# A change to a kernel

A Trainium2 kernel in raw Bass. Each change is traced through the code before it is run; then its result is given, and at the end why.

## The inputs

From the reference program:

~~~python
D_MODEL = 1024
BATCH = 1
SEQ = 2048
DEPTH = 1
CTX_LEN = 256
GRID_W = 64
F32 = jnp.float32
EPS = 1e-6
N_MOD = 6
D_MIX = D_MODEL
D_LRU = D_MIX // 2
LRU_BLOCKS = 8
LRU_BLOCK_DIM = D_LRU // LRU_BLOCKS
CONV_W = 4
LRU_C = 8.0
D_RET = D_MIX - D_LRU
RET_HEADS = 4
RET_HEAD_DIM = D_RET // RET_HEADS
RET_CHUNK = 128
ROPE_BASE = 10000.0
N_EXPERTS = 64
TOP_K = 6
N_GROUPS = 8
TOP_GROUPS = 4
D_EXPERT = D_MODEL // 4
D_SHARED = D_EXPERT
ROUTE_SCALE = 2.5
MOE_BLOCK = 128
kernel_name = "hybrid_lru_retention_moe_dit_block"
_drawn_inputs = setup_inputs
def setup_inputs(seed: int = 0) -> dict:
    key = jax.random.key(seed)
    ks = jax.random.split(key, 28)
    def nrm(k, shape, scale):
        return jax.random.normal(k, shape, F32) * scale
    u = jax.random.uniform(ks[15], (DEPTH, 2, D_LRU), F32, minval=0.9, maxval=0.999)
    s = u ** (1.0 / LRU_C)
    return {
        'x': nrm(ks[0], (BATCH, SEQ, D_MODEL), 1.0),
        'c': nrm(ks[1], (BATCH, D_MODEL), 1.0),
        'ctx': nrm(ks[2], (BATCH, CTX_LEN, D_MODEL), 1.0),
        'c_ctx': nrm(ks[3], (D_MODEL,), 1.0),
        'w_mod': nrm(ks[4], (DEPTH, D_MODEL, N_MOD * D_MODEL), D_MODEL ** -0.5),
        'b_mod': nrm(ks[5], (DEPTH, N_MOD * D_MODEL), 0.01),
        'norm_mix': 1.0 + nrm(ks[6], (DEPTH, D_MODEL), 0.01),
        'norm_ffn': 1.0 + nrm(ks[7], (DEPTH, D_MODEL), 0.01),
        'w_in': nrm(ks[8], (DEPTH, D_MODEL, 2 * D_LRU + 4 * D_RET), D_MODEL ** -0.5),
        'conv_w': nrm(ks[9], (DEPTH, CONV_W, D_LRU), CONV_W ** -0.5),
        'conv_b': nrm(ks[10], (DEPTH, D_LRU), 0.01),
        'lru_w_rec': nrm(ks[11], (DEPTH, 2, LRU_BLOCKS, LRU_BLOCK_DIM, LRU_BLOCK_DIM), LRU_BLOCK_DIM ** -0.5),
        'lru_b_rec': nrm(ks[12], (DEPTH, 2, D_LRU), 0.01),
        'lru_w_in': nrm(ks[13], (DEPTH, 2, LRU_BLOCKS, LRU_BLOCK_DIM, LRU_BLOCK_DIM), LRU_BLOCK_DIM ** -0.5),
        'lru_b_in': nrm(ks[14], (DEPTH, 2, D_LRU), 0.01),
        'lru_lambda': jnp.log(s) - jnp.log1p(-s),
        'w_out': nrm(ks[16], (DEPTH, D_MIX, D_MODEL), D_MIX ** -0.5),
        'w_router': nrm(ks[17], (DEPTH, D_MODEL, N_EXPERTS), D_MODEL ** -0.5),
        'b_router': nrm(ks[18], (DEPTH, N_EXPERTS), 0.01),
        'w_exp_gate': nrm(ks[19], (DEPTH, N_EXPERTS, D_MODEL, D_EXPERT), D_MODEL ** -0.5),
        'w_exp_up': nrm(ks[20], (DEPTH, N_EXPERTS, D_MODEL, D_EXPERT), D_MODEL ** -0.5),
        'w_exp_down': nrm(ks[21], (DEPTH, N_EXPERTS, D_EXPERT, D_MODEL), D_EXPERT ** -0.5),
        'w_sh_gate': nrm(ks[22], (DEPTH, D_MODEL, D_SHARED), D_MODEL ** -0.5),
        'w_sh_up': nrm(ks[23], (DEPTH, D_MODEL, D_SHARED), D_MODEL ** -0.5),
        'w_sh_down': nrm(ks[24], (DEPTH, D_SHARED, D_MODEL), D_SHARED ** -0.5),
        'norm_final': 1.0 + nrm(ks[25], (D_MODEL,), 0.01),
    }
def setup_inputs(seed=0):
    import zlib
    import numpy as np
    out = dict(_drawn_inputs(seed))
    spreads = {}
    factors = {'lru_b_rec': 6.16, 'lru_b_in': 4.414, 'norm_final': 5.312}
    for name, (base, spread) in spreads.items():
        noise = np.random.default_rng([zlib.crc32(name.encode()), seed]).standard_normal(out[name].shape)
        drawn = base * np.exp(spread * noise) if base else spread * noise
        out[name] = __import__('jax').numpy.asarray(drawn.astype(out[name].dtype))
    for name, factor in factors.items():
        out[name] = (out[name] * factor).astype(out[name].dtype)
    return out
~~~

## The kernel

This version passes the check below. Parts that the changes do not touch are left out, as marked.

~~~python
from contextlib import ExitStack
import numpy as np
import concourse.bass as bass
from concourse import mybir
F32 = mybir.dt.float32
F32R = mybir.dt.float32r
I32 = mybir.dt.int32
U32 = mybir.dt.uint32
ALU = mybir.AluOpType
ACT = mybir.ActivationFunctionType
AX = mybir.AxisListType
P = 128
D = 1024
KC = D // P
SEQ = 2048
CTX = 256
NT = SEQ // P
NC = CTX // P
GT = 4
NG = NT // GT
HEADS = 4
DH = 128
HD = HEADS * DH
D_LRU = 512
NCT = D_LRU // P
# ... lines 26 to 29 left out
D_EXP = 256
EPS = 1e-6
ROUTE_SCALE = 2.5
# ... lines 33 to 40 left out
    def __init__(self, eng, sem, base=0):
        self.eng, self.sem, self.base, self.n = eng, sem, base, 0
    def of(self, instruction, next_apart=False):
        self.n += 1
        instruction.then_inc(self.sem, 1)
        self.eng.wait_ge(self.sem, self.base + self.n)
        if next_apart:
            self.eng.nop(nofuse=True)
def wait_apart(eng, semaphore, value):
    if not isinstance(value, int) or value > 0:
        eng.wait_ge(semaphore, value)
        eng.nop(nofuse=True)
def clear(nc, semaphores):
    with nc.Block() as block:
        @block.gpsimd
        def _(pool):
# ... lines 57 to 73 left out
def places(steps, held):
    last = [-1] * len(held)
    count = [0] * len(held)
    at, loads = [], {}
    for s, (_, _, tile) in enumerate(steps):
# ... lines 79 to 89 left out
def front(nc, for_dma, io, mod_d, hx_d, xa_d, ga_d, kr_d, rec_d, yl_d, h2_d, sum_d, list_d, sf, ident):
    N_HEAD, N_REST = 4, 8
    HALF = KC // 2
# ... lines 93 to 96 left out
    before = [0] + [NCT + i * 2 * NCT for i in range(NG)]
# ... lines 98 to 102 left out
        first = sum(turns[i][:c])
        return range(first, first + turns[i][c]) if i + 1 < n_groups else range(0)
    def summed(i, c):
        first = 0 if i == 0 else (i - 1) * sum(sums) + sum(sums[:c])
# ... lines 107 to 110 left out
    def loads(i, j):
# ... lines 112 to 114 left out
    S = passes()
# ... lines 116 to 135 left out
    def stored_out(s):
        p, n, _ = S[s]
# ... lines 138 to 140 left out
    with ExitStack() as ctx:
        def sb(name, shape, dt=F32, held_by=ctx):
            return held_by.enter_context(nc.sbuf_tensor(name, shape, dt))
        def sem(name):
            return ctx.enter_context(nc.semaphore(name))
        def dma_sem(name):
            return for_dma.enter_context(nc.semaphore(name))
# ... lines 148 to 151 left out
        with ExitStack() as first:
# ... lines 153 to 166 left out
            scale = sb("scale", [P, KC, 2], held_by=first)
# ... lines 168 to 214 left out
        x_loaded = [[dma_sem(f"x_loaded{p}{j}") for j in range(GT)] for p in range(2)]
        tanh_done, silu_own, silu_done, mm_done = sem("tanh_done"), sem("silu_own"), sem("silu_done"), sem("mm_done")
        row_done, col_done = sem("row_done"), sem("col_done")
        scale_own, scale_done, consts_set = sem("scale_own"), sem("scale_done"), sem("consts_set")
        sq_done, rstd_own, rstd_done, z_done, t_done = (sem(n) for n in "sq_done rstd_own rstd_done z_done t_done".split())
# ... lines 220 to 239 left out
        sf_done, sbd_done, state_done, zeroed = sem("sf_done"), sem("sbd_done"), sem("state_done"), sem("sb_zeroed")
# ... lines 241 to 243 left out
        a_done, tl_done, a2_done, s2_done, beta_done = (sem(n) for n in "a_done tl_done a2_done s2_done beta_done".split())
# ... lines 245 to 262 left out
        def o_free(eng, s):
            if s >= 2:
                p, n, _ = S[s - 2]
# ... lines 266 to 276 left out
        def _(sp):
# ... lines 278 to 320 left out
            def store_y(c):
                sp.wait_ge(y_done, c + 1)
                dst = yl_d.rearrange("m p (c t) -> c p m t", c=NCT)[c]
                sp.dma_start(dst, yg[:].rearrange("p (m t) -> p m t", t=P)).then_inc(y_stored, 16)
            for i, c in steps():
# ... lines 326 to 336 left out
                if c < tiles[i]:
                    sp.wait_ge(lo_done, (i + 1) * KC)
                    dst = hx_d[first_tile[i] + c].rearrange("p a n -> p (a n)")
# ... lines 340 to 428 left out
        def _(pool):
# ... lines 430 to 440 left out
            def load_rest(q):
# ... lines 442 to 445 left out
                src = io["w_mod_rest"][q // 2, :, q % 2 * HALF * 512:(q % 2 + 1) * HALF * 512]
# ... lines 447 to 529 left out
        def _(act):
# ... lines 531 to 589 left out
            def gate_tanh(i, ns):
                c, d = i // 2, i % 2
                for n in ns:
# ... lines 593 to 600 left out
                    act.activation((tr, ti)[n % 2][:, lo:hi], ps_g[:, k % 4, 0:hi - lo], ACT.Tanh,
                                   bias=hbias[:, c, d, n % 2:n % 2 + 1], scale=0.5).then_inc(gt_done, 1)
# ... lines 603 to 654 left out
        def _(dve):
# ... lines 656 to 739 left out
            def row(b):
# ... lines 741 to 857 left out
            for s, (p, n, tile) in enumerate(S):
                if s == 1:
                    settled(dve)
                if p in (0, 2):
# ... lines 862 to 868 left out
                    else:
                        dve.wait_ge(rope_loaded[x % 2], (x // 2 + 1) * 16)
                        done = kr_done if p == 0 else qr_done
# ... lines 872 to 896 left out
        def _(pe):
# ... lines 898 to 963 left out
            def free(s):
                if s < 2:
                    pe.wait_ge(ga_done, n_ga(n_groups - 1, chunks[NG] - 2 + s) + 1)
                else:
                    p, n, _ = S[s - 2]
# ... lines 969 to 1014 left out
            for s, (p, n, tile) in enumerate(S):
# ... lines 1016 to 1022 left out
                if unit(s, 0) is not None:
                    gates(unit(s, 0), range(0, GATES // 2))
# ... lines 1025 to 1031 stand in the diff
        def sem(name):
            return ctx.enter_context(nc.semaphore(name))
        self.br = sb("b_router_s", [P, N_EXP])
# ... lines 1035 to 1039 left out
        self.th = sb("tanh_s", [P, N_EXP])
        self.s = sb("s_r", [P, N_EXP])
        self.sbias = sb("s_biased", [P, N_EXP])
# ... lines 1043 to 1048 left out
        self.gm = sb("group_mask", [P, N_GROUPS])
        self.gb = sb("group_low", [P, N_GROUPS])
# ... lines 1051 to 1053 left out
        self.sel = sb("sel", [P, TOP_K])
        self.ssum = sb("sel_sum", [P, 1])
        self.slot = sb("slot_f", [P, TOP_K])
# ... lines 1057 to 1069 stand in the diff
        eng.wait_ge(semaphore, value)
def half(n, par):
# ... lines 1072 to 1080 stand in the diff
    tops.of(dve.tensor_tensor(R.gs[:], R.gt[:, :, 0], R.gt[:, :, 1], ALU.add), next_apart=True)
    tops.of(dve.max(R.m8[:], R.gs[:]), next_apart=True)
    tops.of(dve.max_index(R.i8[:], R.m8[:], R.gs[:]))
    tops.of(dve.tensor_copy(R.f8[:], R.i8[:]))
    four = [P, N_GROUPS, TOP_GROUPS]
# ... lines 1086 to 1096 stand in the diff
    each = [P, TOP_K, N_EXP]
    tops.of(dve.tensor_tensor(R.eq6[:, b], R.iota[:, None, :].broadcast_to(each),
                              R.f8[:, 0:TOP_K, None].broadcast_to(each), ALU.is_equal))
    wait_over_zero(dve, R.rank_done, t)
    dve.tensor_reduce(R.chosen[:], R.eq6[:, b].rearrange("p j e -> p e j"), AX.X, ALU.add).then_inc(R.chosen_done, 1)
    tops.of(dve.tensor_tensor(R.prod[:], R.eq6[:, b], R.s[:, None, :].broadcast_to(each), ALU.mult))
# ... lines 1103 to 1111 stand in the diff
    for i in range(2):
        last = pe.matmul(ps[:, i * N_EXP:(i + 1) * N_EXP], R.order[:, i], R.chosen[:], start=True, stop=True)
    last.then_inc(R.rank_done, 1)
def place(dve, R, t, b, ps):
    slots = Count(dve, R.slot_own, t * 3)
    dve.wait_ge(R.rank_done, t + 1)
# ... lines 1118 to 1133 left out
def mixer_out(nc, for_dma, io, mod_d, hx_d, rec_d, yl_d, h2_d, h2t_d, sum_d, list_d, sf, ident, R, pre, pre_loaded):
    with ExitStack() as ctx:
        def sb(name, shape, dt=F32):
            return ctx.enter_context(nc.sbuf_tensor(name, shape, dt))
        semaphores = []
        def sem(name, held_by=ctx):
            semaphores.append(held_by.enter_context(nc.semaphore(name)))
            return semaphores[-1]
        def dma_sem(name):
            return sem(name, for_dma)
        wo = [sb("w_out_hi", [P, KC, D]), sb("w_out_lo", [P, KC, D])]
        wr = sb("w_router_s", [P, KC, N_EXP])
        dmat = sb("dmat_s", [P, HD])
        xi = sb("xi_s", [P, 2, HD])
        gc = sb("gc_m", [P, HEADS])
        g1 = sb("g1_row", [P, D])
# ... lines 1150 to 1155 stand in the diff
        yl = [sb("yl_hi", [P, 2, NCT * P]), sb("yl_lo", [P, 2, NCT * P])]
        q_t = sb("q_t", [P, HD])
        qf_t = sb("qf_t", [P, HD])
        qb_t = sb("qb_t", [P, HD])
        at = sb("scores_t", [P, HD])
        sfs = sb("sf_m", [P, 2, HD])
        sfd = sb("sf_decayed", [P, HD])
# ... lines 1163 to 1167 left out
        x1 = sb("x1", [P, 2, D])
# ... lines 1169 to 1176 left out
        ps_u = ctx.enter_context(nc.psum_tensor("ps_u", [P, 2, 512], F32))
        ps_t = ctx.enter_context(nc.psum_tensor("ps_tr", [P, 2, 512], F32))
        ps_q = ctx.enter_context(nc.psum_tensor("ps_qt", [P, 512], F32))
        ps_y = ctx.enter_context(nc.psum_tensor("ps_yt", [P, 512], F32))
        c_loaded = dma_sem("m_c_loaded")
        wo_loaded = [dma_sem(f"wo_loaded{k}") for k in range(4)]
        rec_loaded = [dma_sem("rec_loaded0"), dma_sem("rec_loaded1")]
# ... lines 1184 to 1201 stand in the diff
            for n in range(-1, 5):
                step(n, n % 2)
# ... lines 1204 to 1208 left out
        def wo_raw(k):
            return (x1, h2)[k % 4 // 2][:, k % 2]
        def on(n, lag):
            return not isinstance(n, int) or 0 <= n - lag < NT
        def wait(eng, semaphore, value):
            if not isinstance(value, int) or value > 0:
                eng.wait_ge(semaphore, value)
        def row(t):
            return bass.ds(t, 1)
        @block.sync
        def _(sp):
            def step(n, par):
                if on(n, -1):
                    wait_apart(sp, o_done, n)
                    wait_apart(sp, y_done, n)
                    if not isinstance(n, int) or n >= 1:
                        wait_apart(sp, sf_done, n + 1)
                    src = rec_d[row(n + 1)].rearrange("a p n -> (a p) n")
                    sp.dma_start(rec[:, 1 - par], src).then_inc(rec_loaded[1 - par], 16)
                if on(n, 2):
                    sp.wait_ge(h2_done, n - 1)
                    sp.dma_start(h2_d[bass.ds((n - 2) * P, P)], h2[:, par]).then_inc(h2_stored[par], 16)
                    sp.wait_ge(ht_copied, (n - 1) * 2)
# ... lines 1232 to 1245 stand in the diff
                             (R.order[:].rearrange("p d n -> p (d n)"), io["order"]), (R.iota[:], io["iota"]),
                             (R.kcol[:], io["kcol"]), (R.token[:], io["token"]), (R.carry[:], io["list_base"]),
# ... lines 1248 to 1257 stand in the diff
            step(0, 0)
            for k in range(4, KC):
                sp.wait_ge(wo_lo, k - 3)
                sp.dma_start(wo_raw(k), io["w_out"][:, k]).then_inc(wo_loaded[k - 4], 16)
            for n in range(1, 3):
                step(n, n % 2)
            sp.dma_start(pre[:].rearrange("p a (c n) -> p (a c) n", n=512),
                         io["experts"][0, 0:8].rearrange("c p n -> p c n")).then_inc(pre_loaded, 16)
# ... lines 1266 to 1272 left out
                sp.wait_ge(h2_stored[b], 16 * NT // 2)
                sp.wait_ge(x1_stored[b], 16 * NT // 2)
# ... lines 1275 to 1282 stand in the diff
                    wait(pool, o_done, n)
                    pool.tensor_tensor(qb_t[:], q_t[:], xi[:, 1], ALU.mult).then_inc(qb_done, 1)
                    wait(pool, sf_done, n + 1)
# ... lines 1286 to 1291 stand in the diff
                    t = n - 2
                    wait(pool, h2s_done, t - 1)
                    wait_apart(pool, sqx_done, t + 1)
                    pool.tensor_scalar(rstd[:, par:par + 1], ssq[:, par:par + 1], 1.0 / D, EPS,
                                       ALU.mult, ALU.add).then_inc(rstd_own, 1)
                    pool.wait_ge(rstd_own, t + 1)
                    pool.tensor_tensor(rstd[:, par:par + 1], rstd[:, par:par + 1], mhalf[:], ALU.pow).then_inc(rstd_done, 1)
                    pool.wait_ge(h2s_done, t + 1)
                    pool.tensor_tensor(h2[:, par], h2[:, par], b2[:], ALU.add).then_inc(h2_done, 1)
                if on(n, 4):
                    enlist(pool, R, n - 4, par, list_d)
                if on(n, 0):
                    wait(pool, y_done, n)
                    wait_apart(pool, sqo_done, (n + 1) * HEADS)
# ... lines 1306 to 1316 stand in the diff
            def step(n, par):
# ... lines 1318 to 1324 stand in the diff
                    act.wait_ge(yt_done, n)
# ... lines 1326 to 1332 stand in the diff
                    wait(act, rstd_done, n - 3)
                    act.activation(sq_x[:], x1[:, par], ACT.Square, accum_out=ssq[:, par:par + 1]).then_inc(sqx_done, 1)
                if on(n, 0):
                    act.wait_ge(x_loaded[par], (half(n, par) + 1) * 32)
                    wait(act, u1_done, n - 1)
                    act.activation(yl[0][:, par].bitcast(F32R), yl_raw[:, par], ACT.Copy).then_inc(yl_hi, 1)
                if on(n, 2):
                    for b in range(2):
                        act.wait_ge(ht_done, (n - 2) * 2 + b + 1)
                        wait(act, r_done, n - 2)
                        wait(act, ht_stored, (n - 2) * 16)
                        act.activation(h2_t[:, b * 4:(b + 1) * 4].rearrange("p k t -> p (k t)"), ps_t[:, b],
                                       ACT.Copy).then_inc(ht_copied, 1)
                if on(n, 0):
                    act.wait_ge(o_done, n + 1)
                    wait(act, rh_done, n)
                    wait(act, sqo_done, n * HEADS)
# ... lines 1350 to 1373 stand in the diff
                    dve.tensor_tensor(y_t[1][:].bitcast(F32R), ps_y[:], y_t[0][:], ALU.subtract).then_inc(yt_lo, 1)
# ... lines 1375 to 1384 stand in the diff
                    t = n - 2
                    dve.wait_ge(rstd_done, t + 1)
                    wait(dve, h2_stored[par], half(t, par) * 16)
                    wait(dve, ht_done, (t - 1) * 2)
                    dve.scalar_tensor_tensor(h2[:, par], x1[:, par], rstd[:, par:par + 1], a2[:],
                                             ALU.mult, ALU.mult).then_inc(h2s_done, 1)
                if on(n, 4):
                    place(dve, R, n - 4, par, ps_q)
                if on(n, 3):
                    choose(dve, R, n - 3, 1 - par)
                if on(n, 1):
                    t, b = n - 1, 1 - par
# ... lines 1397 to 1406 stand in the diff
                    for h in range(HEADS):
                        e = slice(h * DH, (h + 1) * DH)
                        last = dve.scalar_tensor_tensor(y[:, e], ps_o[:, e], rh[:, h:h + 1],
                                                        rec[:, par, 5 * HD + h * DH:5 * HD + (h + 1) * DH], ALU.mult, ALU.mult)
                    last.then_inc(y_done, 1)
                if isinstance(n, int) and n == NT + 1:
                    place(dve, R, NT - 2, 1 - par, ps_q)
                if isinstance(n, int) and n == 0:
                    for k in range(KC):
                        dve.wait_ge(wo_hi, k + 1)
                        dve.tensor_tensor(wo[1][:, k].bitcast(F32R), wo_raw(k), wo[0][:, k], ALU.subtract).then_inc(wo_lo, 1)
# ... lines 1418 to 1422 left out
        def _(pe):
            def out_products(i, x, first, start, stop):
                for p, (a, b) in enumerate(((0, 0), (0, 1), (1, 0))):
                    for k in range(NCT):
                        last = pe.matmul(ps_u[:, i], x[a][:, k * P:(k + 1) * P].bitcast(F32R),
# ... lines 1428 to 1430 left out
            pe.wait_ge(c_loaded, 16 * N_CONST)
            def step(n, par):
                q = 1 - par
# ... lines 1434 to 1439 stand in the diff
                                            ident[:])
                    last.then_inc(qt_done, 1)
                if on(n, 1):
# ... lines 1443 to 1452 stand in the diff
                    pe.wait_ge(y_done, n)
                    wait(pe, yt_lo, n - 1)
# ... lines 1455 to 1457 left out
                if on(n, 0):
                    pe.wait_ge(qt_copied, n + 1)
                    wait(pe, th_done, n - 2)
                    for h in range(HEADS):
                        e = slice(h * DH, (h + 1) * DH)
# ... lines 1463 to 1469 stand in the diff
                if on(n, 1):
                    pe.wait_ge(yt_lo, n)
                    for i, u_done in enumerate((u0_done, u1_done)):
                        out_products(i, y_t, NCT, False, True).then_inc(u_done, 1)
                if on(n, 2):
                    pe.wait_ge(h2_done, n - 1)
                    for i in range(2):
                        wait(pe, ht_copied, (n - 3) * 2 + i + 1)
# ... lines 1478 to 1543 left out
    both = []
# ... lines 1545 to 1551 left out
def constants():
# ... lines 1553 to 1571 left out
    xi = np.exp(np.stack([(i + 1)[None] * g[:, None], (128 - i)[None] * g[:, None]]))
    out["xi"] = np.repeat(xi.reshape(1, -1), P, 0).astype(np.float32)
    return out
def experts(nc, for_dma, io, mod_d, h2_d, h2t_d, sum_d, list_d, ident, R, pre, pre_loaded, blocks_row, ends_row):
    RING = 2
    WE = KC * 2 * D_EXP
    WD = D_EXP // P * D
    W = WE + WD
    CHUNK = 1024
    N_GU, N_D = WE // CHUNK, WD // CHUNK
    STAGES = WE // D
    with ExitStack() as ctx:
        def sb(name, shape, dt=F32):
            return ctx.enter_context(nc.sbuf_tensor(name, shape, dt))
        semaphores = []
        def sem(name, held_by=ctx):
            semaphores.append(held_by.enter_context(nc.semaphore(name)))
            return semaphores[-1]
        def dma_sem(name):
            return sem(name, for_dma)
        w_raw = sb("w_exp", [P, RING * W])
# ... lines 1593 to 1598 left out
        th = sb("tanh_e", [P, 2, D_EXP])
# ... lines 1600 to 1609 left out
        ps_h = ctx.enter_context(nc.psum_tensor("ps_h", [P, 2, 512], F32))
        ps_x = ctx.enter_context(nc.psum_tensor("ps_x", [P, 2, 512], F32))
# ... lines 1612 to 1619 stand in the diff
        gathered = [dma_sem("gathered0"), dma_sem("gathered1")]
        g2_loaded = dma_sem("g2_loaded")
        xt_done, xt_hi, xt_lo, h_done, th_done, hs_own, hg_done = (
            sem(n) for n in "ext_done ext_hi ext_lo eh_done eth_done ehs_own ehg_done".split())
        ht_done, ht_hi, ht_lo, d_done, y_done = (sem(n) for n in "eht_done eht_hi eht_lo ed_done ey_done".split())
        gu_hi, gu_lo, wd_hi, wd_lo = (sem(n) for n in "gu_hi gu_lo wd_hi wd_lo".split())
        tab_own, bcol_done, brow_done, rows_done = sem("tab_own"), sem("bcol_done"), sem("brow_done"), sem("rows_done")
# ... lines 1627 to 1633 left out
        def iterations(eng, step, after=lambda k: None):
# ... lines 1635 to 1644 left out
        def wait(eng, semaphore, value):
            if not isinstance(value, int) or value > 0:
                eng.wait_ge(semaphore, value)
# ... lines 1648 to 1658 left out
        def at_change(eng, at, split, pieces):
# ... lines 1660 to 1665 left out
            with eng.If(first):
                for i in pieces:
                    split(e, i)
        def piece(e, i):
            return bass.ds(e % RING * W + i * CHUNK, CHUNK)
        def raw(e, i):
            if isinstance(e, int) and e == 0 and i < N_GU:
                return pre[:, i]
# ... lines 1674 to 1713 stand in the diff
                    load_free(r * RING + i, i)
            for e in range(NE // RING * RING, NE):
                load_free(e, e % RING)
        @block.gpsimd
        def _(pool):
            pool.memset(ones[:], 1.0).then_inc(rows_done, 1)
            def split(e, i):
                pool.wait_ge(wd_hi, e * N_D + i - N_GU + 1)
                pool.tensor_tensor(w[1][:, piece(e, i)].bitcast(F32R), raw(e, i), w[0][:, piece(e, i)],
                                   ALU.subtract).then_inc(wd_lo, 1)
# ... lines 1724 to 1783 left out
            pool.wait_ge(take_loaded[0], (n + 2) * 16)
# ... lines 1785 to 1800 stand in the diff
                wait(act, h_done, k - 1)
# ... lines 1802 to 1804 left out
            def copy_xt(k, par):
                if isinstance(k, int) and k < NT:
# ... lines 1807 to 1842 left out
        def _(dve):
            own = Count(dve, hs_own)
            def split(e, i):
                dve.wait_ge(gu_hi, e * N_GU + i + 1)
                dve.tensor_tensor(w[1][:, piece(e, i)].bitcast(F32R), raw(e, i), w[0][:, piece(e, i)],
                                  ALU.subtract).then_inc(gu_lo, 1)
            def copy_xt(k, par):
                wait(dve, h_done, k - 1)
                for b in range(2):
                    c = slice(b * 512, (b + 1) * 512)
                    dve.wait_ge(xt_hi, k * 2 + 1 + b)
                    src = stage(k)[:, c] if isinstance(k, int) and k < NT else ps_x[:, b]
# ... lines 1855 to 1942 left out
        def _(pe):
# ... lines 1944 to 2009 left out
def final(nc, for_dma, io, sum_d, out):
    with ExitStack() as ctx:
        def sb(name, shape, dt=F32):
            return ctx.enter_context(nc.sbuf_tensor(name, shape, dt))
        semaphores = []
        def sem(name, held_by=ctx):
            semaphores.append(held_by.enter_context(nc.semaphore(name)))
            return semaphores[-1]
        def dma_sem(name):
            return sem(name, for_dma)
# ... lines 2020 to 2026 left out
        half_set, sq_done, r_own, r_done, o_done = (
            sem(n) for n in "halff_set sqf_done rf_own rf_done of_done".split())
        x_loaded = [dma_sem(f"xf_loaded{t}") for t in range(NT)]
# ... lines 2030 to 2033 left out
        def _(sp):
# ... lines 2035 to 2043 left out
        def _(act):
# ... lines 2045 to 2050 left out
        def _(pool):
# ... lines 2052 to 2060 left out
        def _(dve):
# ... lines 2062 to 2065 left out
def build(nc, io, out):
    def dram(name, shape, dt=F32):
        return nc.dram_tensor(name, shape, dt).ap()
    mod_d = dram("mod_d", (1, 4 * D))
# ... lines 2070 to 2079 left out
    with ExitStack() as for_dma, ExitStack() as ctx:
        ident = ctx.enter_context(nc.sbuf_tensor("ident", [P, P], F32))
        sf = ctx.enter_context(nc.sbuf_tensor("sf_ctx", [P, HD], F32))
        front(nc, for_dma, io, mod_d, hx_d, xa_d, ga_d, kr_d, rec_d, yl_d, h2_d, sum_d, list_d, sf, ident)
        blocks_row = ctx.enter_context(nc.sbuf_tensor("blocks_row", [1, 2, 2 * P], I32))
        ends_row = ctx.enter_context(nc.sbuf_tensor("ends_row", [1, NE + 1], I32))
        with ExitStack() as routing:
            R = Routing(nc, routing, for_dma)
            pre = routing.enter_context(nc.sbuf_tensor("w_shared_raw", [P, 4, D], F32))
            pre_loaded = for_dma.enter_context(nc.semaphore("pre_loaded"))
# ... lines 2090 to 2092 left out
def kernel(**inputs):
# ... lines 2094 to 2096 left out
    arrays, io = {}, {}
    for name, a in layout(inputs).items():
        a = np.ascontiguousarray(a)
        arrays["in_" + name] = a
        io[name] = nc.dram_tensor("in_" + name, a.shape, mybir.dt.from_np(a.dtype), kind="ExternalInput").ap()
# ... lines 2102 to 2105 left out
~~~

## The check

Each version is built for the chip and then run in the instruction-level simulator with its race detector on. The run must end, and the outputs must be finite and agree with the reference within bounds. A version can fail by a data race, a semaphore race, a deadlock, NaN or inf, wrong values, a read of memory that it has not written, or a refusal by the build. The simulator fills memory that was never written with NaN and refuses most reads of bytes that still belong to an earlier tile.

## Change 1, to the kernel above

~~~diff
--- before.py
+++ after.py
@@ -1025,7 +1025,7 @@
                 if unit(s, 1) is not None:
                     gates(unit(s, 1), range(GATES // 2, GATES))
 class Routing:
-    N_TOP = 21
+    N_TOP = 18
     def __init__(self, nc, ctx, for_dma):
         def sb(name, shape, dt=F32):
             return ctx.enter_context(nc.sbuf_tensor(name, shape, dt))
@@ -1057,13 +1057,14 @@
         self.slot64 = sb("slot64", [P, N_EXP])
         self.slot_u = sb("slot_u", [P, 2, TOP_K], U32)
         self.entry = sb("entry", [P, 2, TOP_K, 2], U32)
+        self.s_done = sem("s_r_done")
         self.th_done, self.top_own, self.chosen_done, self.listed_ids, self.rank_done = (
             sem(n) for n in "th_done top_own chosen_done listed_ids rank_done".split())
         self.slot_own, self.slot_done, self.entry_done, self.carry_done = (
             sem(n) for n in "slot_own slot_done entry_done carry_done".split())
         self.listed = [for_dma.enter_context(nc.semaphore(f"listed{i}")) for i in range(2)]
     def semaphores(self):
-        return [self.th_done, self.top_own, self.chosen_done, self.listed_ids, self.rank_done, self.slot_own,
+        return [self.s_done, self.th_done, self.top_own, self.chosen_done, self.listed_ids, self.rank_done, self.slot_own,
                 self.slot_done, self.entry_done, self.carry_done, *self.listed]
 def wait_over_zero(eng, semaphore, value):
     if not isinstance(value, int) or value > 0:
@@ -1072,9 +1073,8 @@
     return (n - par) // 2
 def choose(dve, R, t, b):
     tops = Count(dve, R.top_own, t * R.N_TOP)
-    dve.wait_ge(R.th_done, t + 1)
-    tops.of(dve.tensor_scalar(R.s[:], R.th[:], 0.5, 0.5, ALU.mult, ALU.add))
-    tops.of(dve.tensor_tensor(R.sbias[:], R.s[:], R.br[:], ALU.add), next_apart=True)
+    dve.wait_ge(R.s_done, t + 1)
+    tops.of(dve.scalar_tensor_tensor(R.sbias[:], R.th[:], 0.5, R.br[:], ALU.mult, ALU.add), next_apart=True)
     for g in range(N_GROUPS):
         last = dve.max(R.gt[:, g], R.sbias[:, g * 8:(g + 1) * 8])
     tops.of(last)
@@ -1086,11 +1086,10 @@
     tops.of(dve.tensor_tensor(R.eq4[:], R.iota[:, 0:N_GROUPS, None].broadcast_to(four),
                               R.f8[:, None, 0:TOP_GROUPS].broadcast_to(four), ALU.is_equal))
     tops.of(dve.tensor_reduce(R.gm[:], R.eq4[:], AX.X, ALU.add))
-    tops.of(dve.tensor_scalar(R.gb[:], R.gm[:], -1.0, 1e30, ALU.add, ALU.mult))
+    tops.of(dve.tensor_scalar(R.gb[:], R.gm[:], 2e30, -1e30, ALU.mult, ALU.add))
     by_group = R.sbias[:].rearrange("p (g e) -> p g e", g=N_GROUPS)
     wide = [P, N_GROUPS, N_EXP // N_GROUPS]
-    tops.of(dve.tensor_tensor(by_group, by_group, R.gm[:, :, None].broadcast_to(wide), ALU.mult))
-    tops.of(dve.tensor_tensor(by_group, by_group, R.gb[:, :, None].broadcast_to(wide), ALU.add), next_apart=True)
+    tops.of(dve.tensor_tensor(by_group, by_group, R.gb[:, :, None].broadcast_to(wide), ALU.min), next_apart=True)
     tops.of(dve.max(R.m8[:], R.sbias[:]), next_apart=True)
     tops.of(dve.max_index(R.i8[:], R.m8[:], R.sbias[:]))
     tops.of(dve.tensor_copy(R.f8[:], R.i8[:]))
@@ -1103,9 +1102,9 @@
     tops.of(dve.tensor_reduce(R.sel[:], R.prod[:], AX.X, ALU.add))
     tops.of(dve.tensor_reduce(R.ssum[:], R.sel[:], AX.X, ALU.add))
     tops.of(dve.reciprocal(R.ssum[:], R.ssum[:]))
-    tops.of(dve.tensor_scalar(R.sel[:], R.sel[:], R.ssum[:], ROUTE_SCALE, ALU.mult, ALU.mult))
     wait_over_zero(dve, R.listed[b], half(t, b) * 16 * TOP_K)
-    dve.tensor_copy(R.entry[:, b, :, 1].bitcast(F32), R.sel[:]).then_inc(R.entry_done, 1)
+    dve.tensor_scalar(R.entry[:, b, :, 1].bitcast(F32), R.sel[:], R.ssum[:], ROUTE_SCALE,
+                      ALU.mult, ALU.mult).then_inc(R.entry_done, 1)
     assert tops.n == R.N_TOP
 def rank(pe, R, t, ps):
     pe.wait_ge(R.chosen_done, t + 1)
@@ -1150,6 +1149,7 @@
         a2 = sb("a2_row", [P, D])
         b2 = sb("b2_row", [P, D])
         mhalf = sb("mhalf_m", [P, 1])
+        phalf = sb("phalf_m", [P, 1])
         rec = sb("rec_m", [P, 2, 6 * HD])
         x = sb("x_m", [P, 2, D])
         yl_raw = sb("yl_m", [P, 2, NCT * P])
@@ -1184,18 +1184,19 @@
         x_loaded = [dma_sem("xm_loaded0"), dma_sem("xm_loaded1")]
         (wo_hi, wo_lo, yl_hi, yl_lo, yt_lo, qt_done, qt_copied, qf_done, qb_done, s_done, at_done,
          o_done, sfd_done, sf_done, sqo_done, rh_own, rh_done, y_own, y_done, yt_done, yt_copied, u0_done, u1_done,
-         x1m_done, x1_done, sqx_done, rstd_own, rstd_done, h2s_done, h2_done, ht_done, ht_copied, r_done) = (
+         x1_done, sqx_done, rstd_own, rstd_done, h2s_done, h2_done, ht_done, ht_copied, r_done) = (
             sem(n) for n in "wo_hi wo_lo yl_hi yl_lo yt_lo qt_done qt_copied qf_done qb_done "
             "s_done at_done o_done sfd_done sf_done sqo_done rh_own rh_done y_own y_done yt_done yt_copied u0_done "
-            "u1_done x1m_done x1_done sqx_done rstdm_own rstdm_done h2s_done h2_done ht_done ht_copied r_done".split())
-        consts_set, a2_done = sem("consts_set"), sem("a2_done")
+            "u1_done x1_done sqx_done rstdm_own rstdm_done h2s_done h2_done ht_done ht_copied r_done".split())
+        consts_set, a2_done, wo_scaled, br_done = sem("consts_set"), sem("a2_done"), sem("wo_scaled"), sem("br_done")
+        g1_loaded = dma_sem("g1_loaded")
         h2_stored = [dma_sem("h2_stored0"), dma_sem("h2_stored1")]
         x1_stored = [dma_sem("x1_stored0"), dma_sem("x1_stored1")]
         ht_stored = dma_sem("h2t_stored")
         th_done, entry_done, carry_done, rank_done = R.th_done, R.entry_done, R.carry_done, R.rank_done
         th = R.th
         rows_loaded = dma_sem("m_rows_loaded")
-        N_CONST, N_ROWS = 10, 4
+        N_CONST, N_ROWS = 10, 3
         clear(nc, semaphores + R.semaphores())
         block = ctx.enter_context(nc.Block())
         def iterations(eng, step):
@@ -1232,14 +1233,13 @@
                     dst = h2t_d[row(n - 2)].rearrange("a p n -> (a p) n")
                     sp.dma_start(dst, h2_t[:].rearrange("p k t -> p (k t)")).then_inc(ht_stored, 16)
                 if on(n, -1):
-                    wait(sp, x1_done, n)
-                    wait(sp, u1_done, n)
+                    wait(sp, x1_done, n * 2)
                     src = io["xt"][row(n + 1 + NC)].rearrange("a p n -> (a p) n")
                     sp.dma_start(x[:, 1 - par], src).then_inc(x_loaded[1 - par], 16)
                     src = yl_d[row(n + 1)].rearrange("a p n -> (a p) n")
                     sp.dma_start(yl_raw[:, 1 - par], src).then_inc(x_loaded[1 - par], 16)
                 if on(n, 1):
-                    wait_apart(sp, x1_done, n)
+                    wait_apart(sp, x1_done, n * 2)
                     sp.dma_start(sum_d[bass.ds((n - 1) * P, P)], x1[:, 1 - par]).then_inc(x1_stored[1 - par], 16)
             step(-1, 1)
             for dst, src in ((dmat[:], io["dmat"]), (xi[:].rearrange("p d n -> p (d n)"), io["xi"]), (gc[:], io["gc"]),
@@ -1248,10 +1248,10 @@
                              (wr[:].rearrange("p k n -> p (k n)"), io["w_router"]),
                              (R.br[:], io["b_router"].broadcast_to([P, N_EXP]))):
                 sp.dma_start(dst, src).then_inc(c_loaded, 16)
+            sp.dma_start(g1[:], mod_d[0:1, 0 * D:1 * D].broadcast_to([P, D])).then_inc(g1_loaded, 16)
             for k in range(4):
                 sp.dma_start(wo_raw(k), io["w_out"][:, k]).then_inc(wo_loaded[k], 16)
-            for dst, src in ((g1[:], mod_d[0:1, 0 * D:1 * D].broadcast_to([P, D])),
-                             (b2[:], mod_d[0:1, 1 * D:2 * D].broadcast_to([P, D])),
+            for dst, src in ((b2[:], mod_d[0:1, 1 * D:2 * D].broadcast_to([P, D])),
                              (a2[:], mod_d[0:1, 2 * D:3 * D].broadcast_to([P, D])),
                              (gain[:], io["gain_ffn"].broadcast_to([P, D]))):
                 sp.dma_start(dst, src).then_inc(rows_loaded, 16)
@@ -1275,8 +1275,15 @@
         @block.gpsimd
         def _(pool):
             pool.memset(mhalf[:], -0.5).then_inc(consts_set, 1)
+            pool.memset(phalf[:], 0.5).then_inc(consts_set, 1)
             pool.wait_ge(c_loaded, 16 * N_CONST)
-            pool.wait_ge(consts_set, 1)
+            pool.wait_ge(consts_set, 2)
+            pool.wait_ge(g1_loaded, 16)
+            def scale_wo(k):
+                pool.wait_ge(wo_loaded[k % 4], (k // 4 + 1) * 16)
+                pool.tensor_tensor(wo_raw(k), wo_raw(k), g1[:], ALU.mult).then_inc(wo_scaled, 1)
+            for k in range(NCT):
+                scale_wo(k)
             def step(n, par):
                 if on(n, 0):
                     pool.wait_ge(qt_copied, n + 1)
@@ -1286,6 +1293,9 @@
                     pool.tensor_tensor(sfd[:].rearrange("p (h e) -> p h e", h=HEADS),
                                        sfs[:, par].rearrange("p (h e) -> p h e", h=HEADS),
                                        gc[:, :, None].broadcast_to([P, HEADS, DH]), ALU.mult).then_inc(sfd_done, 1)
+                    pool.wait_ge(sfd_done, n + 1)
+                    pool.wait_ge(rec_loaded[par], (half(n, par) + 1) * 16)
+                    pool.tensor_tensor(sfs[:, 1 - par], sfd[:], rec[:, par, 2 * HD:3 * HD], ALU.add).then_inc(sf_done, 1)
                 if isinstance(n, int) and n == 1:
                     pool.wait_ge(rows_loaded, 16 * N_ROWS)
                 if on(n, 2):
@@ -1306,11 +1316,9 @@
                     pool.tensor_scalar(rh[:], ms[:], 4.0 / DH, 4.0 * EPS, ALU.mult, ALU.add).then_inc(rh_own, 1)
                     pool.wait_ge(rh_own, n + 1)
                     pool.tensor_tensor(rh[:], rh[:], mhalf[:].broadcast_to([P, HEADS]), ALU.pow).then_inc(rh_done, 1)
-                if on(n, 1):
-                    t, b = n - 1, 1 - par
-                    pool.wait_ge(x_loaded[b], (half(t, b) + 1) * 32)
-                    pool.wait_ge(x1m_done, (t + 1) * 2)
-                    pool.tensor_tensor(x1[:, b], x1[:, b], x[:, b], ALU.add).then_inc(x1_done, 1)
+                if isinstance(n, int) and n == 0:
+                    for k in range(NCT, KC):
+                        scale_wo(k)
             iterations(pool, step)
         @block.scalar
         def _(act):
@@ -1318,7 +1326,6 @@
                 if on(n, 0):
                     act.wait_ge(qt_done, n + 1)
                     wait(act, o_done, n)
-                    wait(act, qf_done, n)
                     wait(act, qb_done, n)
                     act.activation(q_t[:], ps_q[:], ACT.Copy).then_inc(qt_copied, 1)
                 if on(n, 1):
@@ -1326,7 +1333,7 @@
                     wait(act, u1_done, n - 1)
                     act.activation(y_t[0][:].bitcast(F32R), ps_y[:], ACT.Copy).then_inc(yt_copied, 1)
                 if on(n, 2):
-                    act.wait_ge(x1_done, n - 1)
+                    act.wait_ge(x1_done, (n - 1) * 2)
                     if isinstance(n, int) and n == 2:
                         act.wait_ge(a2_done, 1)
                     wait(act, sqx_done, n - 2)
@@ -1350,24 +1357,30 @@
                     for h in range(HEADS):
                         act.activation(sq_o[:, h], ps_o[:, h * DH:(h + 1) * DH], ACT.Square,
                                        accum_out=ms[:, h:h + 1]).then_inc(sqo_done, 1)
+                if isinstance(n, int) and n == 2:
+                    act.wait_ge(consts_set, 2)
                 if on(n, 2):
                     act.wait_ge(r_done, n - 1)
                     wait(act, entry_done, n - 2)
                     act.activation(th[:], ps_s[:, 0:N_EXP], ACT.Tanh, scale=0.5).then_inc(th_done, 1)
+                    act.wait_ge(th_done, n - 1)
+                    act.activation(R.s[:], th[:], ACT.Identity, bias=phalf[:], scale=0.5).then_inc(R.s_done, 1)
                 if isinstance(n, int) and n == 0:
                     for k in range(KC):
-                        act.wait_ge(wo_loaded[k % 4], (k // 4 + 1) * 16)
+                        act.wait_ge(wo_scaled, k + 1)
                         act.activation(wo[0][:, k].bitcast(F32R), wo_raw(k), ACT.Copy).then_inc(wo_hi, 1)
             iterations(act, step)
         @block.vector
         def _(dve):
             dve.wait_ge(c_loaded, 16 * N_CONST)
             dve.tensor_copy(sfs[:, 0], sf[:]).then_inc(sf_done, 1)
+            dve.tensor_scalar(R.br[:], R.br[:], 0.5, None, ALU.add).then_inc(br_done, 1)
+            dve.wait_ge(br_done, 1)
             def step(n, par):
                 if on(n, 0):
                     dve.wait_ge(qt_copied, n + 1)
                     wait(dve, o_done, n)
-                    dve.tensor_tensor(qf_t[:], q_t[:], xi[:, 0], ALU.mult).then_inc(qf_done, 1)
+                    dve.tensor_tensor(qf_t[:], ps_q[:], xi[:, 0], ALU.mult).then_inc(qf_done, 1)
                 if on(n, 1):
                     dve.wait_ge(yt_copied, n)
                     wait(dve, u1_done, n - 1)
@@ -1375,10 +1388,6 @@
                 if on(n, 0):
                     dve.wait_ge(s_done, n + 1)
                     dve.tensor_tensor(at[:], ps_s[:], dmat[:], ALU.mult).then_inc(at_done, 1)
-                    dve.wait_ge(sfd_done, n + 1)
-                    dve.wait_ge(rec_loaded[par], (half(n, par) + 1) * 16)
-                    wait(dve, o_done, n)
-                    dve.tensor_tensor(sfs[:, 1 - par], sfd[:], rec[:, par, 2 * HD:3 * HD], ALU.add).then_inc(sf_done, 1)
                     dve.wait_ge(yl_hi, n + 1)
                     dve.tensor_tensor(yl[1][:, par].bitcast(F32R), yl_raw[:, par], yl[0][:, par], ALU.subtract).then_inc(yl_lo, 1)
                 if on(n, 2):
@@ -1397,10 +1406,11 @@
                     wait(dve, x1_stored[b], half(t, b) * 16)
                     wait(dve, sqx_done, t - 1)
                     wait(dve, h2s_done, t - 1)
+                    dve.wait_ge(x_loaded[b], (half(t, b) + 1) * 32)
                     for i, u_done in enumerate((u0_done, u1_done)):
                         c = slice(i * 512, (i + 1) * 512)
                         dve.wait_ge(u_done, t + 1)
-                        dve.tensor_tensor(x1[:, b, c], ps_u[:, i], g1[:, c], ALU.mult).then_inc(x1m_done, 1)
+                        dve.tensor_tensor(x1[:, b, c], ps_u[:, i], x[:, b, c], ALU.add).then_inc(x1_done, 1)
                 if on(n, 0):
                     dve.wait_ge(rh_done, n + 1)
                     wait(dve, yt_done, n)
@@ -1434,6 +1444,7 @@
                 if on(n, 0):
                     pe.wait_ge(rec_loaded[par], (half(n, par) + 1) * 16)
                     wait(pe, qt_copied, n)
+                    wait(pe, qf_done, n)
                     wait(pe, carry_done, n - 4)
                     for h in range(HEADS):
                         last = pe.transpose(ps_q[:, h * DH:(h + 1) * DH], rec[:, par, 4 * HD + h * DH:4 * HD + (h + 1) * DH],
@@ -1443,10 +1454,11 @@
                     if isinstance(n, int) and n == 1:
                         pe.wait_ge(wo_lo, NCT)
                     pe.wait_ge(yl_lo, n)
-                    wait(pe, x1m_done, (n - 2) * 2 + 1)
+                    wait(pe, x1_done, (n - 2) * 2 + 1)
                     out_products(0, [t[:, q] for t in yl], 0, True, False)
                 if on(n, 4):
                     pe.wait_ge(qt_copied, min(n + 1, NT) if isinstance(n, int) else n + 1)
+                    pe.wait_ge(qf_done, min(n + 1, NT) if isinstance(n, int) else n + 1)
                     wait(pe, carry_done, n - 4)
                     rank(pe, R, n - 4, ps_q)
                 if on(n, 1):
@@ -1463,7 +1475,7 @@
                         last = pe.matmul(ps_s[:, e], rec[:, par, e], q_t[:, e], start=True, stop=True)
                     last.then_inc(s_done, 1)
                 if on(n, 1):
-                    wait(pe, x1m_done, (n - 2) * 2 + 2)
+                    wait(pe, x1_done, (n - 2) * 2 + 2)
                     out_products(1, [t[:, q] for t in yl], 0, True, False)
                     if isinstance(n, int) and n == 1:
                         pe.wait_ge(wo_lo, KC)
@@ -1612,8 +1624,7 @@
         ps_y = ctx.enter_context(nc.psum_tensor("ps_y", [P, 2, 512], F32))
         ps_t = ctx.enter_context(nc.psum_tensor("ps_ht", [P, 512], F32))
         ps_r = ctx.enter_context(nc.psum_tensor("ps_rank", [P, 512], F32))
-        gu_loaded = [dma_sem(f"gu_loaded{i}") for i in range(RING)]
-        wd_loaded = [dma_sem(f"wd_loaded{i}") for i in range(RING)]
+        w_loaded = [[dma_sem(f"w_loaded{i}_{p}") for p in range(N_GU + N_D)] for i in range(RING)]
         xs_loaded = [dma_sem(f"xs_loaded{i}") for i in range(STAGES)]
         take_loaded = [dma_sem("take_loaded0"), dma_sem("take_loaded1")]
         give_loaded = [dma_sem("give_loaded0"), dma_sem("give_loaded1")]
@@ -1674,40 +1685,46 @@
             return w_raw[:, piece(e, i)]
         def stage(k):
             return w_raw[:, k % STAGES * D:(k % STAGES + 1) * D]
-        def loaded(eng, e, loads):
-            for i in range(RING):
-                wait(eng, loads[i], (e + RING - i) // RING * 16)
+        def loaded(eng, e, i):
+            for slot in range(RING):
+                n = (e + RING - slot) // RING if slot or i >= N_GU else e // RING
+                wait(eng, w_loaded[slot][i], n * 16)
         def slots(eng, k):
             first = eng.value_load(blocks_row[0:1, 1, bass.ds(k, 1)], min_val=0, max_val=LIST * NE // P + TAIL - 1)
             return list_d[bass.ds(first * P, P)]
         @block.sync
         def _(sp):
-            def load(e, slot, first, size, done):
-                src = io["experts"][bass.ds(e, 1), first // 512:(first + size) // 512].rearrange("a c p n -> (a p) c n")
-                to = slot * W + first
-                sp.dma_start(w_raw[:, to:to + size].rearrange("p (c n) -> p c n", n=512), src).then_inc(done[slot], 16)
+            def load(row, slot, i):
+                src = io["experts"][bass.ds(row, 1), i * 2:i * 2 + 2].rearrange("a c p n -> (a p) c n")
+                to = slot * W + i * CHUNK
+                sp.dma_start(w_raw[:, to:to + CHUNK].rearrange("p (c n) -> p c n", n=512), src).then_inc(w_loaded[slot][i], 16)
             def load_shared(k):
                 sp.dma_start(stage(k), h2t_d[k]).then_inc(xs_loaded[k % STAGES], 16)
             def load_free(e, slot):
-                sp.wait_ge(gu_lo, (e - RING + 1) * N_GU)
-                load(e, slot, 0, WE, gu_loaded)
-                sp.wait_ge(wd_lo, (e - RING + 1) * N_D)
-                load(e, slot, WE, WD, wd_loaded)
+                for i in range(N_GU):
+                    sp.wait_ge(gu_lo, (e - RING) * N_GU + i + 1)
+                    load(e, slot, i)
+                for i in range(N_D):
+                    sp.wait_ge(wd_lo, (e - RING) * N_D + i + 1)
+                    load(e, slot, N_GU + i)
             for k in range(2):
                 load_shared(k)
-            load(0, 0, WE, WD, wd_loaded)
+            for i in range(N_GU, N_GU + N_D):
+                load(0, 0, i)
             sp.dma_start(g2[:], mod_d[0:1, 3 * D:4 * D].broadcast_to([P, D])).then_inc(g2_loaded, 16)
             for k in range(2, STAGES):
                 load_shared(k)
-            load(1, 1, 0, WE, gu_loaded)
-            load(1, 1, WE, WD, wd_loaded)
+            for i in range(N_GU + N_D):
+                load(1, 1, i)
             for k in range(STAGES, NT):
                 sp.wait_ge(xt_lo, (k - STAGES + 1) * 2)
                 load_shared(k)
             sp.wait_ge(xt_lo, NT * 2)
-            load(2, 0, 0, WE, gu_loaded)
+            for i in range(N_GU):
+                load(2, 0, i)
             sp.wait_ge(wd_lo, N_D)
-            load(2, 0, WE, WD, wd_loaded)
+            for i in range(N_GU, N_GU + N_D):
+                load(2, 0, i)
             load_free(3, 1)
             with sp.Fori(2, NE // RING) as r:
                 for i in range(RING):
@@ -1785,16 +1802,14 @@
         @block.scalar
         def _(act):
             def split_gu(e, i):
-                if i == 0:
-                    if isinstance(e, int) and e == 0:
+                if isinstance(e, int) and e == 0:
+                    if i == 0:
                         act.wait_ge(pre_loaded, 16)
-                    else:
-                        act.wait_ge(gu_loaded[0], e // RING * 16)
-                        act.wait_ge(gu_loaded[1], (e + 1) // RING * 16)
+                else:
+                    loaded(act, e, i)
                 act.activation(w[0][:, piece(e, i)].bitcast(F32R), raw(e, i), ACT.Copy).then_inc(gu_hi, 1)
             def split_d(e, i):
-                if i == N_GU:
-                    loaded(act, e, wd_loaded)
+                loaded(act, e, i)
                 act.activation(w[0][:, piece(e, i)].bitcast(F32R), raw(e, i), ACT.Copy).then_inc(wd_hi, 1)
             def copy_shared(k, par):
                 act.wait_ge(xs_loaded[k % STAGES], (k // STAGES + 1) * 16)
~~~

### Trace

1. Hunks in order.
 - `N_TOP` goes 21 to 18.
 - `Routing` gains semaphore `s_done`, also listed in `semaphores()`.
 - `choose`: `R.s` is no longer made on DVE; `sbias` comes from `R.th`; `gb` and a `min` replace multiply and add; the entry write absorbs the scaling.
 - Mixer: new `phalf`, `wo_scaled`, `br_done`, `g1_loaded`; `x1m_done` goes; `N_ROWS` is 3.
 - sp: `x1_done` counts double; g1 loads earlier.
 - pool: scales `wo_raw` in place, takes over the `sfs` update, loses the x1 add.
 - act: drops the `qf_done` wait, writes `R.s`, waits on `wo_scaled`.
 - dve: shifts `R.br`, reads `ps_q` for `qf_t`, writes `x1` directly.
 - pe: waits on `qf_done` and on renamed `x1_done`.
 - experts: one load semaphore per slot and piece.

2. Does `assert tops.n == R.N_TOP` hold? The `tops.of` calls are sbias 1, gt 2, gs 3, max 4, max_index 5, f8 6, eq4 7, gm 8, gb 9, min 10, max 11, max_index 12, f8 13, eq6 14, prod 15, sel 16, ssum 17, reciprocal 18. It holds, and the base `t * R.N_TOP` follows.

3. Values in `choose`. `gb` is 2e30·gm − 1e30: 1e30 for gm = 1, −1e30 for gm = 0. The minimum keeps a chosen group's scores and gives −1e30 elsewhere, as multiply and add did. `sbias` is 0.5·th + (br + 0.5), the same sum regrouped; the difference is rounding. The entry is sel·(1/ssum)·2.5 as before; `sel` and `ssum` are waited for by their `tops.of`, and the `listed[b]` wait still stands before the entry write.

4. Is `R.br` ready? The ten constants are dmat, xi, gc, order, iota, kcol, token, carry, wr and br, so `16 * N_CONST` covers br. DVE adds 0.5 after that wait and waits on `br_done` before any step. The shift happens once. Closed.

5. `R.s` now comes from act. At step n the tile is n−2: Tanh takes `th_done` to n−1, `act.wait_ge(th_done, n - 1)` matches, then Identity writes `R.s`. DVE's `choose` for t waits `s_done` at t+1, and reads both `th` and `s`. Overwriting: at n = 3 act waits `entry_done` 1, which ends `choose(0)`, after `prod` read `R.s`. At n = 3 `choose(0)` needs `s_done` 1 from act's step 2, so there is no cycle. `phalf` is written by pool, and act's `wait_ge(consts_set, 2)` at n = 2 precedes the first use. ScalarE takes a `[128,1]` bias. Closed.

6. The scaled weights. Multiplying the columns of w_out by g1 before the product equals scaling its result. Slots: `wo_raw(0..3)` and `wo_raw(4..7)` share four rows of `x1` and `h2`.
 - Pool waits `g1_loaded` 16 and `wo_loaded[k]` 16, then multiplies in place; act waits `wo_scaled` k+1; DVE waits `wo_hi`; sp reloads slot 0 after `wo_lo` 1.
 - For k = 4 pool waits `wo_loaded[0]` 32.

7. Can step 0 lock? Pool scales k = 0..3 before steps, needing only DMAs that sp has issued before `step(0, 0)`. Sp's step 0 has zero-valued waits. Pool then does qb, sfd, sfs and rh; DVE reaches its `wo_lo` loop after `rh_done` 1, which pool raises before `scale_wo(4)`. Act's `sqo_done` also precedes its own loop. The chain scaled 1, hi 1, lo 1, load 4, scaled 5 moves forward. The first x1 write at n = 1 follows `u0_done`, and pe reaches that after `wo_lo` KC. No cycle.

8. `sfs` on pool. Two engines now raise `sf_done`: could a wait be met by the wrong one? DVE raises 1 once; pool at n = 0 waits for 1 before its own update raises 2. The increments form one chain. Overwriting `sfs[:, 1 - par]`: pe's read for tile n−1 ends at `o_done` n, and pool still has `wait(pool, o_done, n)` earlier in this step. Pool's own sfd read of it ended at `sfd_done` n. `sfd` is rewritten only after `sf_done` n+1. The next load of `rec[par]`, at sp step n+1, waits `sf_done` n+2, raised by this update. All operands are SBUF, legal for GpSimd.

9. The removed DVE wait on `rec_loaded` also covered the read of `rec[:, par, 5 * HD ...]` for `y`. DVE waits `qt_copied` n+1, act raised that after `qt_done` n+1, and pe transposed only after `rec_loaded[par]`. The order survives through that chain.

10. `ps_q` read by act and then DVE. Could both touch the bank at once? The PSUM page of the Trainium skill says any two engines on one bank and quadrant collide, reads included. DVE waits `qt_copied` n+1 first, so act is done. Pe's next transposes wait `qt_copied` n and `qf_done` n; `rank` waits both at min(n+1, 16). At n = 16 and above the value is 16, the total. Act's dropped `qf_done` guarded `q_t`, which DVE no longer reads; pool's read is guarded by `qb_done` and pe's by `o_done`.
 - A cycle? Pe in step n waits `qf_done` n+1; DVE raises it at the head of step n, needing `qt_copied` n+1 and `o_done` n. DVE's step n−1 needs pe only up to step n−1: `u1_done` n−1, `rank_done` n−4, and `rh_done` n through `o_done` n. `place(n-4)` follows qf in DVE's step n. Closed.

11. `x1` now gets `ps_u + x` on DVE, two increments per tile. One operand is PSUM, one SBUF, which VectorE allows. At n = 1, t = 0: DVE waits `x_loaded[0]` 32, then raises 1 and 2. Act at n = 2 waits 2, sp's store at n = 1 waits 2. Pe for tile 1 (n = 2) waits 1 before bank 0 and 2 before bank 1. Middle, n = 8: sp waits 16 before loading x tile 9 over tile 7, all eight tiles 0..7 being summed. The same wait frees `yl_raw`: `yl_lo` of tile 7 precedes that x1 on DVE, and act's `yl_hi` precedes `yl_lo`. The dropped `u1_done` is implied, since DVE waited on it. The last store, n = 16, waits 32 = 16·2.

12. Experts. N_GU = 4096/1024 = 4, N_D = 2048/1024 = 2. Source blocks `i*2:i*2+2` are 1024 columns, destination `slot*W + i*1024`; both match the former ranges.
 - `loaded`: e = 0, i = 4: slot 0 gives 1, slot 1 gives 0. e = 1: GU slot 0 gives 0, slot 1 gives 1. e = 2, i = 0: slot 0 gives 1, right as expert 0's gate/up came from `pre`; i = 4 gives 2. e = 3: slot 1 gives 2. Last, e = 63: slot 1 gives 32.
 - At e = 2 slot 1 is rechecked at 16 while load 3 may be rising towards 32. Act already saw 16 for that piece at e = 1, so the recheck decides nothing.

13. `load_free(e)`: piece i waits `gu_lo` (e−2)·4+i+1, the split of exactly that piece two experts earlier; for e = 4, i = 0 it is 9, expert 2's first. DVE's subtraction follows act's read through `gu_hi`, so the raw piece is free. The wd waits run likewise with 2. The wait is no later than the former full-expert one, so no new cycle. Stages occupy slot 0's first 4096 columns; loads for expert 2 there stand after `xt_lo` NT·2.

14. Resources. `phalf` is one word per partition. Semaphores grow by eight in experts and a few in the mixer; the total cannot be formed because the front's list is left out. `tensor_scalar` with `None` as second scalar has no earlier printed example, and its builder is not printed.

15. Weighing: no printed line breaks order, count or value. The riskiest new access is DVE's read of `ps_q`, closed by `dve.wait_ge(qt_copied, n + 1)` against act's read, and by `wait(pe, qf_done, n)` and the same wait before `rank` against pe's next writes. The remaining doubt is a builder limit or an omitted line. The forecast is a pass.

Verdict before the run: it passes the check (chance of passing: 86 in 100).

### Result

The version passed the check. It also gave the right result on a Trainium2 chip.

## Why change 1 passed

A near version failed with a data race:

~~~text
PsumBankConflict: PSUM bank conflict (core 0): Activation READ(ps_qt) and the earlier DVE READ(ps_qt) both use PSUM bank 6, partitions 0-31, and nothing orders them: the earlier instruction is DVE instruction #484 and engine Activation is only synchronized with DVE instructions through #481.
Prior Instruction I-7565 : DVE TensorTensor wait:S[qt_done]>=1 out=[dt.float32@qf_t_set:[[512, 128], [1, 512]]] in=[dt.float32@ps_qt_set:[[512, 128], [1, 512]], dt.float32@xi_s_set:[[1024, 128], [1, 512]]] op=AluOpType.mult  update:S[qf_done]++1
[cut]
~~~

From that version to this one:

~~~diff
--- before.py
+++ after.py
@@ -1379,5 +1379,5 @@
             def step(n, par):
                 if on(n, 0):
-                    dve.wait_ge(qt_done, n + 1)
+                    dve.wait_ge(qt_copied, n + 1)
                     wait(dve, o_done, n)
                     dve.tensor_tensor(qf_t[:], ps_q[:], xi[:, 0], ALU.mult).then_inc(qf_done, 1)
~~~

The change makes DVE read the PSUM tile `ps_q` directly, in `dve.tensor_tensor(qf_t[:], ps_q[:], xi[:, 0], ALU.mult)`. Act already reads that tile in `act.activation(q_t[:], ps_q[:], ACT.Copy)`. Both become ready once pe's transposes raise `qt_done`.

The deciding rule is on the PSUM page of the Trainium skill: two engines may not touch one bank and quadrant at once, reads against reads included.

Here `dve.wait_ge(qt_copied, n + 1)` holds DVE back until act's copy has completed. Pe rewrites the bank only after `wait(pe, qf_done, n)`, and `rank` only after its own wait on `qf_done`.

The near version differs in that one line. It has `dve.wait_ge(qt_done, n + 1)`, and the message names a DVE TensorTensor with `S[qt_done]>=1`, the value for n = 0. Act's read of `ps_qt` and that DVE read share bank 6, partitions 0-31, and "nothing orders them". The Act/DVE pair is stated by the message. By the skill page such a pair can raise `PSUM_COLLISION` and return wrong data; the near version on a chip is not run.

The other moved work keeps its order: `sfs` on pool stands behind `wait(pool, o_done, n)`, and the `x1` counts double consistently in every printed wait.

The trace in hindsight. The forecast was right. Step 10 decided it: it asked whether act and DVE could touch the `ps_q` bank together and closed it with `qt_copied` n+1, the very line the near version lacks. One step slips, in step 12, without bearing on the verdict. Recounted: 18 `tops.of` calls; `x1_done` 16 at n = 8 and 32 at n = 16; `gu_lo` 9 for e = 4, i = 0; eight more semaphores in experts. Step 12's "Last, e = 63" is right in its arithmetic but e = 63 is not the last expert: the line with `NE` is left out, but index 0 takes its gate/up weights from `w_shared_raw` and the reference has 64 routed experts, so the last index is inferred to be 64, where `loaded` gives 32 for slot 0's gate/up pieces, 33 for its down pieces and 32 for slot 1. Step 14's two open doubts, the semaphore total and `tensor_scalar` with `None`, are settled: the version built and ran correctly.

To carry over. When a second engine is moved to read a PSUM tile directly, in a bank and quadrant that another engine also reads, check that one of the two readers waits for the other's completion and not just the writer's, and that the next writer waits for both readers, directly or through a chain of waits.
